# Bias row of the second score product in attention: K-side constant rows filled in the heads phase, and that product taken over all 128 partitions

A Trainium2 kernel in raw Bass, reviewed for correctness before it was run.

## The reference

~~~python
import jax, jax.numpy as jnp
from jax import lax
import numpy as np
D_MODEL = 1024
BATCH = 1
SEQ = 2048
DEPTH = 2
GRID_W = 64
CTX_LEN = 256
HEAD_DIM = 64
N_Q_HEADS = 12
N_KV_HEADS = 4
Q_PER_KV = N_Q_HEADS // N_KV_HEADS
ATTN_W = N_Q_HEADS * HEAD_DIM
KV_W = N_KV_HEADS * HEAD_DIM
ROPE_THETA = 10000.0
ROPE_PAIRS = HEAD_DIM // 4
Q_BLOCK = 128
N_FGROUPS = 4
FGROUP_W = 64
FNET_W = N_FGROUPS * FGROUP_W
EVEN_MIX_W = ATTN_W + FNET_W
EVEN_IN_W = 2 * ATTN_W + 2 * KV_W + 2 * FNET_W
EVEN_SPLITS = [ATTN_W, 2 * ATTN_W, 2 * ATTN_W + KV_W, 2 * ATTN_W + 2 * KV_W, 2 * ATTN_W + 2 * KV_W + FNET_W]
MLSTM_HEADS = 4
MLSTM_HEAD_DIM = 256
MLSTM_W = MLSTM_HEADS * MLSTM_HEAD_DIM
CHUNK = 128
N_GATES = 4 * MLSTM_HEADS
ODD_IN_W = 5 * MLSTM_W + N_GATES
ODD_SPLITS = [MLSTM_W, 2 * MLSTM_W, 3 * MLSTM_W, 4 * MLSTM_W, 5 * MLSTM_W]
N_EVEN = (DEPTH + 1) // 2
N_ODD = DEPTH // 2
ALPHA = (2.0 * DEPTH) ** 0.25
BETA = (8.0 * DEPTH) ** -0.25
EPS = 1e-6
kernel_name = 'hybrid_gqa_fnet_mlstm_prefix_dit'
def layer_norm(x):
    xf = x.astype(jnp.float32)
    mu = jnp.mean(xf, -1, keepdims=True)
    var = jnp.mean(jnp.square(xf - mu), -1, keepdims=True)
    return ((xf - mu) * lax.rsqrt(var + EPS)).astype(x.dtype)
def rms_norm(x, gain):
    xf = x.astype(jnp.float32)
    y = xf * lax.rsqrt(jnp.mean(jnp.square(xf), -1, keepdims=True) + EPS)
    return (y * gain.astype(jnp.float32)).astype(x.dtype)
def axial_rope_tables(n_tokens):
    rows = n_tokens // GRID_W
    row_idx = jnp.repeat(jnp.arange(rows, dtype=jnp.float32), GRID_W)
    col_idx = jnp.tile(jnp.arange(GRID_W, dtype=jnp.float32), rows)
    inv_freq = jnp.power(ROPE_THETA, -jnp.arange(ROPE_PAIRS, dtype=jnp.float32) / ROPE_PAIRS)
    ang = jnp.concatenate([row_idx[:, None] * inv_freq, col_idx[:, None] * inv_freq], axis=-1)
    return jnp.cos(ang), jnp.sin(ang)
def apply_rope(x, cos, sin):
    xf = x.astype(jnp.float32)
    half = HEAD_DIM // 2
    x1, x2 = xf[..., :half], xf[..., half:]
    cs, sn = cos[None, :, None, :], sin[None, :, None, :]
    return jnp.concatenate([x1 * cs - x2 * sn, x1 * sn + x2 * cs], axis=-1).astype(x.dtype)
def attend(q, k, v):
    s = jnp.einsum('bqhgd,bkhd->bhgqk', q, k, preferred_element_type=jnp.float32) * (HEAD_DIM ** -0.5)
    p = jax.nn.softmax(s, axis=-1).astype(v.dtype)
    return jnp.einsum('bhgqk,bkhd->bqhgd', p, v)
def blocked_attention(q, k, v):
    b, t = q.shape[:2]
    nb = t // Q_BLOCK
    qb = q.reshape(b, nb, Q_BLOCK, N_KV_HEADS, Q_PER_KV, HEAD_DIM).transpose(1, 0, 2, 3, 4, 5)
    o = lax.map(lambda qi: attend(qi, k, v), qb)
    return o.transpose(1, 0, 2, 3, 4, 5).reshape(b, t, ATTN_W)
def fourier_mix(u, gain, w_mix):
    un = rms_norm(u, gain).astype(jnp.float32)
    f = jnp.fft.fft2(un, axes=(1, 3), norm='ortho').real.astype(u.dtype)
    return jnp.einsum('btgc,gcd->btgd', f, w_mix)
def mlstm_scan(q, k, v, log_i, log_f, state):
    b, t, h, d = q.shape
    nc = t // CHUNK
    to_chunks = lambda a: a.reshape(b, nc, CHUNK, h, d).transpose(1, 0, 3, 2, 4)
    g_chunks = lambda a: a.reshape(b, nc, CHUNK, h).transpose(1, 0, 3, 2)
    mask = jnp.tril(jnp.ones((CHUNK, CHUNK), dtype=bool))
    def step(carry, inp):
        c_mat, n_vec, m = carry
        qc, kc, vc, li, lf = inp
        cum = jnp.cumsum(lf, axis=-1)
        d_log = jnp.where(mask, cum[..., :, None] - cum[..., None, :] + li[..., None, :], -jnp.inf)
        inter = cum + m[..., None]
        m_t = jnp.maximum(inter, jnp.max(d_log, axis=-1))
        d_w = jnp.exp(d_log - m_t[..., None])
        inter_w = jnp.exp(inter - m_t)
        s = jnp.einsum('bhtd,bhsd->bhts', qc, kc) * d_w
        num = jnp.einsum('bhts,bhse->bhte', s, vc) + inter_w[..., None] * jnp.einsum('bhtd,bhde->bhte', qc, c_mat)
        den = jnp.sum(s, axis=-1) + inter_w * jnp.einsum('bhtd,bhd->bht', qc, n_vec)
        out = num / jnp.maximum(jnp.abs(den), jnp.exp(-m_t))[..., None]
        tot = cum[..., -1]
        w_log = tot[..., None] - cum + li
        m_new = jnp.maximum(tot + m, jnp.max(w_log, axis=-1))
        w = jnp.exp(w_log - m_new[..., None])
        decay = jnp.exp(tot + m - m_new)
        kw = kc * w[..., None]
        c_new = decay[..., None, None] * c_mat + jnp.einsum('bhsd,bhse->bhde', kw, vc)
        n_new = decay[..., None] * n_vec + jnp.sum(kw, axis=2)
        return (c_new, n_new, m_new), out
    state, outs = lax.scan(step, state, (to_chunks(q), to_chunks(k), to_chunks(v), g_chunks(log_i), g_chunks(log_f)))
    return outs.transpose(1, 0, 3, 2, 4).reshape(b, t, h, d), state
def zero_state(b):
    return (jnp.zeros((b, MLSTM_HEADS, MLSTM_HEAD_DIM, MLSTM_HEAD_DIM), jnp.float32),
            jnp.zeros((b, MLSTM_HEADS, MLSTM_HEAD_DIM), jnp.float32),
            jnp.zeros((b, MLSTM_HEADS), jnp.float32))
def bidir_mlstm(q, k, v, gates, state_f, state_b):
    li_f, lf_f, li_b, lf_b = gates
    flip = lambda a: jnp.flip(a, axis=1)
    h_f, end_f = mlstm_scan(q, k, v, li_f, lf_f, state_f)
    h_b, end_b = mlstm_scan(flip(q), flip(k), flip(v), flip(li_b), flip(lf_b), state_b)
    return h_f + flip(h_b), end_f, end_b
def even_mixer(h_lat, h_ctx, w_in, q_gain, k_gain, f_gain, w_fmix, w_out, cos, sin, need_ctx):
    def project(h):
        b, t = h.shape[:2]
        q, ga, k, v, u, gb = jnp.split(h @ w_in, EVEN_SPLITS, axis=-1)
        q = rms_norm(q.reshape(b, t, N_Q_HEADS, HEAD_DIM), q_gain)
        k = rms_norm(k.reshape(b, t, N_KV_HEADS, HEAD_DIM), k_gain)
        return q, ga, k, v.reshape(b, t, N_KV_HEADS, HEAD_DIM), u.reshape(b, t, N_FGROUPS, FGROUP_W), gb
    def merge(a, ga, f, gb):
        b, t = ga.shape[:2]
        y = jnp.concatenate([a * jax.nn.silu(ga), f.reshape(b, t, FNET_W) * jax.nn.silu(gb)], axis=-1)
        return y @ w_out
    qc, gac, kc, vc, uc, gbc = project(h_ctx)
    ql, gal, kl, vl, ul, gbl = project(h_lat)
    ql = apply_rope(ql, cos, sin)
    kl = apply_rope(kl, cos, sin)
    k_all = jnp.concatenate([kc, kl], axis=1)
    v_all = jnp.concatenate([vc, vl], axis=1)
    y_lat = merge(blocked_attention(ql, k_all, v_all), gal, fourier_mix(ul, f_gain, w_fmix), gbl)
    y_ctx = None
    if need_ctx:
        b, t = qc.shape[:2]
        a_ctx = attend(qc.reshape(b, t, N_KV_HEADS, Q_PER_KV, HEAD_DIM), kc, vc).reshape(b, t, ATTN_W)
        y_ctx = merge(a_ctx, gac, fourier_mix(uc, f_gain, w_fmix), gbc)
    return y_lat, y_ctx
def odd_mixer(h_lat, h_ctx, w_in, gate_bias, w_out, need_ctx):
    def project(h):
        b, t = h.shape[:2]
        q, k, v, o, z, g = jnp.split(h @ w_in, ODD_SPLITS, axis=-1)
        heads = lambda a: a.astype(jnp.float32).reshape(b, t, MLSTM_HEADS, MLSTM_HEAD_DIM)
        g = (g.astype(jnp.float32) + gate_bias.astype(jnp.float32)).reshape(b, t, 4, MLSTM_HEADS)
        gates = (g[:, :, 0], jax.nn.log_sigmoid(g[:, :, 1]), g[:, :, 2], jax.nn.log_sigmoid(g[:, :, 3]))
        return heads(q), heads(k) * (MLSTM_HEAD_DIM ** -0.5), heads(v), o, z, gates
    def merge(hsum, o, z):
        b, t = o.shape[:2]
        y = jax.nn.sigmoid(o) * hsum.reshape(b, t, MLSTM_W).astype(o.dtype) * jax.nn.silu(z)
        return y @ w_out
    b = h_lat.shape[0]
    qc, kc, vc, oc, zc, gc = project(h_ctx)
    hc, end_f, end_b = bidir_mlstm(qc, kc, vc, gc, zero_state(b), zero_state(b))
    ql, kl, vl, ol, zl, gl = project(h_lat)
    hl, _, _ = bidir_mlstm(ql, kl, vl, gl, end_f, end_b)
    y_lat = merge(hl, ol, zl)
    y_ctx = merge(hc, oc, zc) if need_ctx else None
    return y_lat, y_ctx
def setup_inputs(seed: int = 0) -> dict:
    key = jax.random.key(seed)
    ks = jax.random.split(key, 17)
    nrm = lambda k, shape, std: jax.random.normal(k, shape, jnp.float32) * std
    lin = jnp.linspace(3.0, 6.0, MLSTM_HEADS, dtype=jnp.float32)
    zer = jnp.zeros((MLSTM_HEADS,), jnp.float32)
    gate_base = jnp.concatenate([zer, lin, zer, lin])
    return {
        'x': nrm(ks[0], (BATCH, SEQ, D_MODEL), 1.0),
        'c': nrm(ks[1], (BATCH, D_MODEL), 1.0),
        'ctx': nrm(ks[2], (BATCH, CTX_LEN, D_MODEL), 1.0),
        'c_ctx': nrm(ks[3], (D_MODEL,), 1.0),
        'ada_w': nrm(ks[4], (DEPTH, D_MODEL, 3 * D_MODEL), 0.5 * D_MODEL ** -0.5),
        'ada_b': nrm(ks[5], (DEPTH, 3 * D_MODEL), 0.02),
        'post_ln_gain': 1.0 + nrm(ks[6], (DEPTH, D_MODEL), 0.02),
        'post_ln_bias': nrm(ks[7], (DEPTH, D_MODEL), 0.02),
        'even_w_in': nrm(ks[8], (N_EVEN, D_MODEL, EVEN_IN_W), D_MODEL ** -0.5),
        'even_q_gain': 1.0 + nrm(ks[9], (N_EVEN, HEAD_DIM), 0.02),
        'even_k_gain': 1.0 + nrm(ks[10], (N_EVEN, HEAD_DIM), 0.02),
        'even_f_gain': 1.0 + nrm(ks[11], (N_EVEN, N_FGROUPS, FGROUP_W), 0.02),
        'even_w_fmix': nrm(ks[12], (N_EVEN, N_FGROUPS, FGROUP_W, FGROUP_W), FGROUP_W ** -0.5),
        'even_w_out': nrm(ks[13], (N_EVEN, EVEN_MIX_W, D_MODEL), BETA * EVEN_MIX_W ** -0.5),
        'odd_w_in': nrm(ks[14], (N_ODD, D_MODEL, ODD_IN_W), D_MODEL ** -0.5),
        'odd_gate_bias': gate_base + nrm(ks[15], (N_ODD, N_GATES), 0.1),
        'odd_w_out': nrm(ks[16], (N_ODD, MLSTM_W, D_MODEL), BETA * MLSTM_W ** -0.5),
    }
def reference(x, c, ctx, c_ctx, ada_w, ada_b, post_ln_gain, post_ln_bias,
              even_w_in, even_q_gain, even_k_gain, even_f_gain, even_w_fmix, even_w_out,
              odd_w_in, odd_gate_bias, odd_w_out):
    n_tokens = x.shape[1]
    cos, sin = axial_rope_tables(n_tokens)
    silu_c = jax.nn.silu(c)
    silu_cc = jax.nn.silu(c_ctx)
    for i in range(DEPTH):
        last = i == DEPTH - 1
        sh_l, sc_l, g_l = jnp.split(silu_c @ ada_w[i] + ada_b[i], 3, axis=-1)
        sh_c, sc_c, g_c = jnp.split(silu_cc @ ada_w[i] + ada_b[i], 3, axis=-1)
        h_lat = layer_norm(x) * (1.0 + sc_l[:, None, :]) + sh_l[:, None, :]
        h_ctx = layer_norm(ctx) * (1.0 + sc_c) + sh_c
        if i % 2 == 0:
            j = i // 2
            y_lat, y_ctx = even_mixer(h_lat, h_ctx, even_w_in[j], even_q_gain[j], even_k_gain[j],
                                      even_f_gain[j], even_w_fmix[j], even_w_out[j], cos, sin, not last)
        else:
            j = i // 2
            y_lat, y_ctx = odd_mixer(h_lat, h_ctx, odd_w_in[j], odd_gate_bias[j], odd_w_out[j], not last)
        x = layer_norm(ALPHA * x + g_l[:, None, :] * y_lat) * post_ln_gain[i] + post_ln_bias[i]
        if not last:
            ctx = layer_norm(ALPHA * ctx + g_c * y_ctx) * post_ln_gain[i] + post_ln_bias[i]
    return x
_drawn_inputs = setup_inputs
def setup_inputs(seed=0):
    import zlib
    import numpy as np
    out = dict(_drawn_inputs(seed))
    spreads = {}
    factors = {'even_q_gain': 8.0, 'even_k_gain': 8.0, 'even_f_gain': 21.807}
    for name, (base, spread) in spreads.items():
        noise = np.random.default_rng([zlib.crc32(name.encode()), seed]).standard_normal(out[name].shape)
        drawn = base * np.exp(spread * noise) if base else spread * noise
        out[name] = __import__('jax').numpy.asarray(drawn.astype(out[name].dtype))
    for name, factor in factors.items():
        out[name] = (out[name] * factor).astype(out[name].dtype)
    return out
~~~

## The kernel before

This version produced NaN or inf:

~~~text
NonfiniteError: dt.float32@ac_st0_set:[[1024, 128], [512, 2], [1, 256]]_acted has 5013 nonfinite elements, 7.64923095703125%
~~~

Parts that the change does not touch are left out, as marked.

~~~python
from contextlib import ExitStack
import numpy as np
import concourse.bass as bass
from concourse import mybir
F32 = mybir.dt.float32
F32R = mybir.dt.float32r
ALU = mybir.AluOpType
ACT = mybir.ActivationFunctionType
AX = mybir.AxisListType
P = 128
D = 1024
KD = D // P
SEQ, CTX = 2048, 256
T = SEQ + CTX
NT = T // P
CT = CTX // P
LT = SEQ // P
GRID_W = 64
HD = 64
NQ, NKV = 12, 4
QPK = NQ // NKV
QW, KVW, FW = NQ * HD, NKV * HD, 256
MH, MD = 4, 256
W0_COLS = 2560
W1_COLS = 5 * D
CH = 512
EPS = 1e-6
ALPHA = 4.0 ** 0.25
MASKED = 1e30
C_QK, C_V, C_U, C_GATE = 0, QW + KVW, QW + 2 * KVW, QW + 2 * KVW + FW
C1_K, C1_V, C1_Q, C1_O, C1_Z = (i * D for i in range(5))
NR = 36
DIR_ROW = (0, 32)
PARTS = ((0, 10), (10, 8))
VW = HD
class Memory:
    def __init__(self, nc):
        self.nc, self.stack, self.all, self.sems = nc, ExitStack(), ExitStack(), []
    def sb(self, name, shape, dt=F32):
        return self.stack.enter_context(self.nc.sbuf_tensor(name, shape, dt))
    def ps(self, name, shape=(P, 512)):
        return self.stack.enter_context(self.nc.psum_tensor(name, list(shape), F32))
    def sem(self, name, count=None):
        new = [self.nc.alloc_semaphore(name if count is None else f"{name}{i}") for i in range(count or 1)]
# ... lines 45 to 65 left out
def modulation(nc, m, a, s, keep):
# ... lines 67 to 82 left out
    NCH = 6
# ... lines 84 to 92 left out
    PER_LAYER = 6
# ... lines 94 to 160 left out
def normalised(nc, m, layer, x_src, mod, h_hi, h_lo, first, count, ident, w_src, wbuf):
# ... lines 162 to 172 left out
    HALF, PIECE = count // 2 - 2, KD // 2
# ... lines 174 to 285 left out
def split_mm(nc, out, s_hi, s_lo, m_hi, m_lo, start, stop):
    nc.tensor.matmul(out, s_hi, m_hi, start=start, stop=False)
    nc.tensor.matmul(out, s_hi, m_lo, start=False, stop=False)
    return nc.tensor.matmul(out, s_lo, m_hi, start=False, stop=stop)
def projected(nc, m, tag, w_src, out, h_hi, h_lo, wbuf, chunks, first, tiles, gates=None, ahead=0):
    wst, whi, wlo = wbuf
    nt = len(tiles)
    NS = nt // 2
# ... lines 294 to 435 left out
def heads(nc, m, a, s, keep, kres, vres):
    NHD = NQ + NKV
# ... lines 438 to 446 left out
    half, eps = m.sb("hd_half", [P, C_GATE // HD]), m.sb("hd_eps", [P, C_GATE // HD])
    prod = m.sb("hd_prod", [P, 4, NHD, 32])
    rot = m.sb("hd_rot", [P, 2, NHD, HD])
    parts = m.sb("hd_parts", [P, NQ + 2 * NKV, P], F32R)
    qt = m.sb("hd_qt", [P, 2, NQ, P], F32R)
    NGR = (NQ + 2 * NKV) // 4
    tp = [m.ps(f"hd_tp{i}") for i in range(NGR)]
    const, ld, ones_done = m.sem("hd_const"), m.sem("hd_ld", 2), m.sem("hd_ones")
    raw_used, un_done = m.sem("hd_raw_used", 2), m.sem("hd_un_done", 2)
    vhi_done, un_half = m.sem("hd_vhi", 2), m.sem("hd_un_half")
    sq_done, ss_done, rs_done, ready = m.sem("hd_sq_done"), m.sem("hd_ss_done"), m.sem("hd_rs_done"), m.sem("hd_ready")
    chain, nrm_done, prod_done, rot_done = (m.sem("hd_" + x) for x in ("chain", "nrm_done", "prod_done", "rot_done"))
    hi_done, lo_done = m.sem("hd_hi_done"), m.sem("hd_lo_done")
    tr_done, tr_out, stored, un_stored = m.sem("hd_tr", NGR), m.sem("hd_tr_out", NGR), m.sem("hd_stored", 2), m.sem("hd_un_stored", 2)
    ident = keep["ident"]
    bq = C_QK + D
    with nc.Block() as block:
        @block.sync
        def _(sp):
            sp.dma_start(gq[:], a["qk_gain"].broadcast_to([P, D])).then_inc(const, 16)
            sp.dma_start(gf[:], a["f_gain"].broadcast_to([P, FW])).then_inc(const, 16)
            with sp.Fori(0, NT // 2) as v:
                for p in range(2):
                    t = 2 * v + p
                    sp.wait_ge(vhi_done[p], v)
                    sp.wait_ge(raw_used[p], v)
                    sp.wait_ge(un_done[p], v)
                    sp.dma_start(raw[:, p, :], s["proj0"][bass.ds(t * P, P), 0:C_GATE]).then_inc(ld[p], 16)
                    sp.dma_start(rope[:, p], a["rope"][bass.ds(t * P, P)]).then_inc(ld[p], 16)
        @block.scalar
        def _(act):
            def squares(n, p, v):
                act.wait_ge(ld[p], 32 * v + 32)
                act.wait_ge(ss_done, n)
                nc.scalar.activation(sq[:], raw[:, p, :], ACT.Square).then_inc(sq_done, 1)
            def values_high(n, p, v):
                nc.scalar.activation(vres[:, n, :, 0:HD], raw[:, p, C_V:C_U].rearrange("p (h d) -> p h d", d=HD), ACT.Copy).then_inc(vhi_done[p], 1)
            def high_part(n, p, v):
                for g in range(NGR):
                    act.wait_ge(tr_done[g], n)
                act.wait_ge(rot_done, n + 1)
                nc.scalar.activation(parts[:, 0:NHD, 0:HD], rot[:, p], ACT.Copy).then_inc(hi_done, 1)
                nc.scalar.activation(parts[:, NQ:NHD, HD:P], rot[:, p, NQ:NHD, :], ACT.Copy).then_inc(hi_done, 1)
            def out_of_psum(n, p, v):
                for g in range(NGR):
                    act.wait_ge(tr_done[g], n + 1)
                    if g == 0:
                        act.wait_ge(stored[p], 16 * v)
                    rows = slice(0, HD if g == 4 else P)
                    src = tp[g][rows].rearrange("p (h n) -> p h n", n=P)
                    dst = qt[:, p, 4 * g:4 * g + 4, :] if g < 3 else kres[rows, 4 * (g - 3):4 * (g - 3) + 4, bass.ds(n * P, P)]
                    nc.scalar.activation(dst, src, ACT.Copy).then_inc(tr_out[g], 1)
                for g in range(3):
                    act.wait_ge(tr_out[g], n + 1)
                act.dma_start(s["q"][:, :, bass.ds(n * P, P)].rearrange("h p n -> p h n"), qt[:, p].bitcast(F32)).then_inc(stored[p], 16)
                act.wait_ge(un_done[p], v + 1)
                act.dma_start(s["un"][bass.ds(n * P, P), :], un[:, p, :]).then_inc(un_stored[p], 16)
            def before():
                squares(0, 0, 0)
                values_high(0, 0, 0)
                squares(1, 1, 0)
            def body(n, p, v):
                high_part(n, p, v)
                tile(squares, NT, n, p, v, 2)
                tile(values_high, NT, n, p, v, 1)
                out_of_psum(n, p, v)
            over_turns(act, NT, before, body)
            for p in range(2):
                act.wait_ge(stored[p], 16 * (NT // 2))
                act.wait_ge(un_stored[p], 16 * (NT // 2))
        @block.gpsimd
        def _(pool):
            nc.gpsimd.memset(half[:], -0.5).then_inc(ready, 1)
            nc.gpsimd.memset(eps[:], HD * EPS).then_inc(ready, 1)
            pool.wait_ge(ready, 2)
            pool.wait_ge(const, 34)
            with pool.Fori(0, NT // 2) as v:
                for p in range(2):
                    n = 2 * v + p
                    pool.wait_ge(ss_done, n + 1)
                    nc.gpsimd.tensor_tensor(rs[:], ss[:], eps[:], ALU.add).then_inc(ready, 1)
                    pool.wait_ge(ready, n + 3)
                    nc.gpsimd.tensor_tensor(rs[:], rs[:], half[:], ALU.pow).then_inc(rs_done, 1)
                    pool.wait_ge(rs_done, n + 1)
                    pool.wait_ge(un_stored[p], 16 * v)
                    nc.gpsimd.tensor_tensor(un[:, p].rearrange("p (h d) -> p h d", d=HD), raw[:, p, C_U:C_GATE].rearrange("p (h d) -> p h d", d=HD),
                                            rs[:, C_U // HD:].unsqueeze(2).broadcast_to([P, FW // HD, HD]), ALU.mult).then_inc(un_half, 1)
                    pool.wait_ge(nrm_done, n + 1)
                    pool.wait_ge(rot_done, n)
                    nc.gpsimd.tensor_tensor(prod[:, 2], nrm[:, :, 32:64], rope[:, p, 1, :].unsqueeze(1).broadcast_to([P, NHD, 32]), ALU.mult).then_inc(prod_done, 1)
                    nc.gpsimd.tensor_tensor(prod[:, 3], nrm[:, :, 32:64], rope[:, p, 0, :].unsqueeze(1).broadcast_to([P, NHD, 32]), ALU.mult).then_inc(prod_done, 1)
                    pool.wait_ge(un_half, n + 1)
                    nc.gpsimd.tensor_tensor(un[:, p], un[:, p], gf[:], ALU.mult).then_inc(un_done[p], 1)
        @block.vector
        def _(dve):
            dve.wait_ge(const, 32)
            nc.vector.tensor_scalar(gq[:, QW:], gq[:, QW:], float(HD) ** 0.5, None, ALU.mult).then_inc(const, 1)
            nc.vector.tensor_scalar(gf[:], gf[:], float(HD) ** 0.5, None, ALU.mult).then_inc(const, 1)
            dve.wait_ge(const, 34)
            K = 3
            def sums(n, p, v):
                dve.wait_ge(sq_done, n + 1)
                dve.wait_ge(rs_done, n)
                nc.vector.tensor_reduce(ss[:], sq[:].rearrange("p (h d) -> p h d", d=HD), AX.X, ALU.add).then_inc(ss_done, 1)
            def norms(n, p, v):
                c = Steps(dve, chain, n * K)
                dve.wait_ge(rs_done, n + 1)
                dve.wait_ge(prod_done, 2 * n)
                c.did(nc.vector.tensor_tensor(nrm[:], raw[:, p, 0:bq].rearrange("p (h d) -> p h d", d=HD), rs[:, 0:NHD].unsqueeze(2).broadcast_to([P, NHD, HD]), ALU.mult))
                c.wait()
                nc.vector.tensor_tensor(nrm[:], nrm[:], gq[:].rearrange("p (h d) -> p h d", d=HD), ALU.mult).then_inc(nrm_done, 1)
                dve.wait_ge(nrm_done, n + 1)
                c.did(nc.vector.tensor_tensor(prod[:, 0], nrm[:, :, 0:32], rope[:, p, 0, :].unsqueeze(1).broadcast_to([P, NHD, 32]), ALU.mult))
                nc.vector.tensor_tensor(prod[:, 1], nrm[:, :, 0:32], rope[:, p, 1, :].unsqueeze(1).broadcast_to([P, NHD, 32]), ALU.mult).then_inc(raw_used[p], 1)
            def rotation(n, p, v):
                dve.wait_ge(chain, n * K + 2)
                dve.wait_ge(raw_used[p], v + 1)
                dve.wait_ge(prod_done, 2 * n + 2)
                nc.vector.tensor_tensor(rot[:, p, :, 0:32], prod[:, 0], prod[:, 2], ALU.subtract).then_inc(chain, 1)
                nc.vector.tensor_tensor(rot[:, p, :, 32:64], prod[:, 1], prod[:, 3], ALU.add).then_inc(rot_done, 1)
            def low_part(n, p, v):
                dve.wait_ge(hi_done, 2 * n + 2)
                dve.wait_ge(rot_done, n + 1)
                nc.vector.tensor_tensor(parts[:, 0:NQ, HD:P], rot[:, p, 0:NQ, :], parts[:, 0:NQ, 0:HD].bitcast(F32), ALU.subtract).then_inc(lo_done, 1)
                for i in range(2):
                    nc.vector.tensor_tensor(parts[:, NHD:, i * HD:(i + 1) * HD], rot[:, p, NQ:NHD, :], parts[:, NQ:NHD, 0:HD].bitcast(F32), ALU.subtract).then_inc(lo_done, 1)
            def before():
                sums(0, 0, 0)
                norms(0, 0, 0)
            def body(n, p, v):
                tile(sums, NT, n, p, v, 1)
                rotation(n, p, v)
                tile(norms, NT, n, p, v, 1)
                low_part(n, p, v)
            over_turns(dve, NT, before, body)
        @block.tensor
        def _(pe):
            with pe.Fori(0, NT // 2) as v:
                for p in range(2):
                    n = 2 * v + p
                    pe.wait_ge(lo_done, 3 * n + 3)
                    for g in range(NGR):
                        pe.wait_ge(tr_out[g], n)
                        for i in range(4):
                            tr = nc.tensor.transpose(tp[g][:, i * P:(i + 1) * P], parts[:, 4 * g + i, :].bitcast(F32), ident[:])
                        tr.then_inc(tr_done[g], 1)
def attention(nc, m, a, s, keep, kres, vres, tag, q0, nq, nb, nk):
    W = nq * P
    NP, NB = nk // 2, QPK * nb
    LAT = NP > 1
    TOTAL = NKV * NB
    RING, QB = 6, 2 if LAT else TOTAL
    U = 3 if LAT else 1
    C = NP // U
    SL = 384 if LAT else nk * P
    NX = nq * nk * P // (2 * SL)
    SLOTS = ((0, 4), (4, 9), (9, 12)) if LAT else ((0, 0),)
    qa, qb = m.sb(tag + "qa", [P, QB, W], F32R), m.sb(tag + "qb", [P, QB, W], F32R)
    e = m.sb(tag + "e", [P, RING, 2, W])
    mx = m.sb(tag + "mx", [P, NX if LAT else nq])
    negm = m.sb(tag + "negm", [P, QB, nq], F32R)
    acc_d, acc_p = m.sb(tag + "acc_d", [P, 2, W]), m.sb(tag + "acc_p", [P, 2, W])
    asum, ot = m.sb(tag + "asum", [P, 2, W]), m.sb(tag + "ot", [P, 2, W])
    rden = m.sb(tag + "rden", [P, nq])
    o = m.sb(tag + "o", [P, 2, nq, HD])
    fold, ones = m.sb(tag + "fold", [P, P]), m.sb(tag + "ones", [P, 1])
    st = [m.ps(tag + f"st{i}", (P, 2, 512)) for i in range(2)]
    sx = m.ps(tag + "sx", (P, 2, 512))
    acc, fo = m.ps(tag + "acc"), m.ps(tag + "fo")
    fold_ld, ones_done, zero_done = m.sem(tag + "fold_ld"), m.sem(tag + "ones"), m.sem(tag + "zero")
    q_ld, row_ld = m.sem(tag + "q_ld", QB), m.sem(tag + "row_ld", QB)
    sx_mm, sx_max, negm_done = m.sem(tag + "sx_mm"), m.sem(tag + "sx_max"), m.sem(tag + "negm")
    st_mm, e_done, pv_mm = m.sem(tag + "st_mm"), m.sem(tag + "e"), m.sem(tag + "pv_mm")
    add_d, add_p, comb_done, asum_done = (m.sem(tag + x) for x in ("add_d", "add_p", "comb", "asum"))
    ot_done, fold_mm, rden_done, o_done = (m.sem(tag + x) for x in ("ot", "fold_mm", "rden", "o"))
    stored = m.sem(tag + "stored", 2)
    fixed = lambda n: isinstance(n, int)
    def over_blocks(eng, body):
        if not LAT:
            for n in range(TOTAL):
                body(n // NB, n, n, n, (n + 1) // NB)
            return
        V = NB // 2
        for g in range(NKV):
            lead = 1 if g == 0 else 0
            for p in range(2 * lead):
                body(g, p, p, 0, g)
            with eng.Fori(lead, V - 1) as v:
                for p in range(2):
                    body(g, v * 2 + (NB * g + p), p, v + V * g, g)
            for p in range(2):
# ... lines 638 to 642 left out
    with nc.Block() as block:
        @block.sync
        def _(sp):
            sp.dma_start(fold[:], a["fold"]).then_inc(fold_ld, 16)
            def load(n, p):
                h = n // nb
                cols = bass.ds((q0 + (n % nb) * nq) * P, W)
                sp.dma_start(qa[:, p, :].bitcast(F32), s["q"][bass.ds(h, 1), :, cols].rearrange("h p n -> p (h n)")).then_inc(q_ld[p], 16)
                sp.dma_start(qb[0:HD, p, :].bitcast(F32), s["q"][bass.ds(h, 1), 0:HD, cols].rearrange("h p n -> p (h n)")).then_inc(q_ld[p], 16)
            def row(n, p):
                sp.wait_ge(negm_done, n + 1)
                if fixed(n) and n == 0:
                    sp.wait_ge(zero_done, 1)
                for i in range(nq):
                    sp.dma_start(qb[HD:HD + 1, p, i * P:(i + 1) * P].bitcast(F32), negm[:, p, i:i + 1].bitcast(F32)).then_inc(row_ld[p], 16)
            def store(n, p):
                sp.wait_ge(o_done, n + 1)
# ... lines 660 to 709 left out
        def _(pool):
            nc.gpsimd.memset(ones[:], 1.0).then_inc(ones_done, 1)
            def sums(n, p):
                pool.wait_ge(e_done, n * NP + 6)
# ... lines 714 to 731 left out
        @block.vector
        def _(dve):
            V = nc.vector
            V.memset(qb[HD:P].bitcast(F32), 0.0).then_inc(zero_done, 1)
            def maxima(n, p, x):
                dve.wait_ge(sx_mm, n * NX + x + 1)
                if x == 0 and not (fixed(n) and n == 0):
                    dve.wait_ge(negm_done, n)
                if LAT:
                    V.tensor_reduce(mx[:, x:x + 1], sx[:, :, 0:SL], AX.XY, ALU.max).then_inc(sx_max, 1)
                else:
                    V.tensor_reduce(mx[:], sx[:, :, 0:SL], AX.X, ALU.max).then_inc(sx_max, 1)
            def bias(n, p, v):
                dve.wait_ge(sx_max, (n + 1) * NX)
                if not (fixed(n) and n < QB):
                    dve.wait_ge(row_ld[p], v * (16 * nq))
                V.tensor_reduce(negm[:, p, :], mx[:].rearrange("p (s c) -> p s c", s=nq), AX.X, ALU.max, negate=True).then_inc(negm_done, 1)
            def add(n, p, i):
                j = (1, 3, 4, 6, 7)[i]
                dve.wait_ge(e_done, n * NP + j + 1)
                if i == 0:
                    if not (fixed(n) and n == 0):
                        dve.wait_ge(comb_done, n)
                    V.tensor_tensor(acc_d[:], e[:, pair(p, 0)], e[:, pair(p, 1)], ALU.add).then_inc(add_d, 1)
                else:
                    dve.wait_ge(add_d, n * 5 + i)
                    V.tensor_tensor(acc_d[:], acc_d[:], e[:, pair(p, j)], ALU.add).then_inc(add_d, 1)
            def norm(n, p, v):
                dve.wait_ge(fold_mm, n + 1)
                V.reciprocal(rden[:], fo[:, 0:nq * (HD + 1)].rearrange("p (s d) -> p s d", s=nq)[:, :, HD]).then_inc(rden_done, 1)
                dve.wait_ge(rden_done, n + 1)
                if not (fixed(n) and n < 2):
                    dve.wait_ge(stored[p % 2], v * 16)
                V.tensor_tensor(o[:, p % 2], fo[:, 0:nq * (HD + 1)].rearrange("p (s d) -> p s d", s=nq)[:, :, 0:HD],
                                rden[:].unsqueeze(2).broadcast_to([P, nq, HD]), ALU.mult).then_inc(o_done, 1)
            def body(g, n, p, v, nxt):
                started = not (fixed(n) and n == 0)
                if not LAT:
                    dve.wait_ge(e_done, n + 1)
                    if n >= 2:
                        dve.wait_ge(fold_mm, n - 1)
                    V.tensor_tensor(asum[:, p % 2, :], e[:, pair(p, 0), 0, :], e[:, pair(p, 0), 1, :], ALU.add).then_inc(asum_done, 1)
                    if started:
                        norm(n - 1, p - 1, (n - 1) // 2)
                    return
                for u in range(U):
                    if u == 0 and started:
                        add(n - 1, 1 - p, 3)
                        add(n - 1, 1 - p, 4)
                    if u == 1:
                        add(n, p, 0)
                    if u == 2:
                        add(n, p, 1)
                        add(n, p, 2)
                        if started:
                            norm(n - 1, 1 - p, v - 1 + p)
                    if nxt is not None:
                        for x in range(*SLOTS[u]):
                            maxima(n + 1, 1 - p, x)
                if nxt is not None:
                    bias(n + 1, 1 - p, v + p)
            for n in range(1 if LAT else TOTAL):
                for x in range(NX):
                    maxima(n, n, x)
                bias(n, n, 0)
            over_blocks(dve, body)
            if LAT:
                add(TOTAL - 1, 1, 3)
                add(TOTAL - 1, 1, 4)
            norm(TOTAL - 1, TOTAL - 1, (TOTAL - 1) // 2)
        @block.tensor
        def _(pe):
            mm = nc.tensor.matmul
            def high_scores(n, p, v, g, x):
                if x == 0:
                    pe.wait_ge(q_ld[p], (v + 1) * 32 if LAT else 32)
                if not (fixed(n) and n == 0 and x == 0):
                    pe.wait_ge(sx_max, n * NX + x)
                for h in range(2):
                    if LAT:
                        i, lo = x // (NX // nq), (2 * (x % (NX // nq)) + h) * SL
                    else:
                        i, lo = h, 0
                    y = mm(sx[:, h, 0:SL], qa[:, p, i * P:(i + 1) * P], kres[:, g, lo:lo + SL], start=True, stop=True)
                y.then_inc(sx_mm, 1)
            def scores(g, n, p, v, j):
                k = n * NP + j
                if j == 0:
                    pe.wait_ge(row_ld[p], (v + 1) * (16 * nq) if LAT else 16 * nq)
                if not (fixed(k) and k < 2):
                    pe.wait_ge(e_done, k - 1)
                dst = st[(NP * p + j) % 2]
                for t in range(2):
                    keys = slice((2 * j + t) * P, (2 * j + t + 1) * P)
                    mm(dst[:, t, 0:W], kres[:, g, keys], qa[:, p, :], start=True, stop=False)
                    y = mm(dst[:, t, 0:W], kres[0:64, NKV + g, keys], qb[0:64, p, :], start=False, stop=True)
                y.then_inc(st_mm, 1)
            def values(g, n, p, j):
                pe.wait_ge(e_done, n * NP + j + 1)
                if j == 0 and not (fixed(n) and n == 0):
                    pe.wait_ge(ot_done, n)
                for t in range(2):
                    y = mm(acc[t * HD:(t + 1) * HD, 0:W], vres[:, 2 * j + t, g, :], e[:, pair(p, j), t, :], start=(j == 0), stop=(j == NP - 1))
                y.then_inc(pv_mm, 1)
            def folded(n, p):
                pe.wait_ge(ot_done, n + 1)
                pe.wait_ge(asum_done, n + 1)
                if not (fixed(n) and n == 0):
                    pe.wait_ge(o_done, n)
                for i in range(nq):
                    at, cols = i * (HD + 1), slice(i * P, (i + 1) * P)
                    mm(fo[:, at:at + HD], ot[:, p % 2, cols], fold[:, 0:HD], start=True, stop=True)
                    y = mm(fo[:, at + HD:at + HD + 1], asum[:, p % 2, cols], ones[:], start=True, stop=True)
                y.then_inc(fold_mm, 1)
            def body(g, n, p, v, nxt):
                started = not (fixed(n) and n == 0)
                last_g = (n - 1) // NB if fixed(n) else g
                if not LAT:
                    scores(g, n, p, 0, 0)
                    if started:
                        values(last_g, n - 1, p - 1, 0)
                    if n >= 2:
                        folded(n - 2, p - 2)
                    return
                for u in range(U):
                    if u == 0 and started:
                        for j in range(NP - C, NP):
                            values(last_g, n - 1, 1 - p, j)
                    if u:
                        for j in range((u - 1) * C, u * C):
                            values(g, n, p, j)
                    at = SLOTS[u][0]
                    for c in range(C):
                        if nxt is not None:
                            high_scores(n + 1, 1 - p, v + p, nxt, at + c)
                        scores(g, n, p, v, u * C + c)
                    if u < 2 and nxt is not None:
                        high_scores(n + 1, 1 - p, v + p, nxt, at + C)
                    if u == 1:
                        if started:
                            folded(n - 1, 1 - p)
                        if nxt is not None:
                            high_scores(n + 1, 1 - p, v + p, nxt, at + C + 1)
            pe.wait_ge(fold_ld, 16)
            pe.wait_ge(ones_done, 1)
            for n in range(1 if LAT else TOTAL):
                for x in range(NX):
                    high_scores(n, n, 0, n // NB, x)
            over_blocks(pe, body)
            n = TOTAL - 1
            if LAT:
                for j in range(NP - C, NP):
                    values(NKV - 1, n, 1, j)
                folded(n, 1)
            else:
                values(NKV - 1, n, n, 0)
                folded(n - 1, n - 1)
                folded(n, n)
class OutWeights:
    def __init__(self, nc, m, layer, w):
        tag = f"ow{layer}_"
        self.nc, self.w, self.tag = nc, w, tag
        self.whi, self.wlo = m.sb(tag + "whi", [P, KD, D], F32R), m.sb(tag + "wlo", [P, KD, D], F32R)
        self.wst = m.sb(tag + "wst", [P, D])
    def signals(self, m):
        self.ld, self.hi, self.lo = (m.sem(self.tag + x) for x in ("ld", "hi", "lo"))
    def load(self, eng, k):
        eng.wait_ge(self.lo, k)
        eng.dma_start(self.wst[:], self.w[bass.ds(k * P, P), :]).then_inc(self.ld, 16)
    def high_part(self, act, k):
        act.wait_ge(self.ld, k * 16 + 16)
        self.nc.scalar.activation(self.whi[:, k, :], self.wst[:], ACT.Copy).then_inc(self.hi, 1)
    def low_part(self, pool, k):
        pool.wait_ge(self.hi, k + 1)
        self.nc.gpsimd.tensor_tensor(self.wlo[:, k, :], self.wst[:], self.whi[:, k, :].bitcast(F32), ALU.subtract).then_inc(self.lo, 1)
def fourier(nc, m, a, s, keep, out_weights):
    jobs = ((0, CT, "dft_ctx"), (CT, LT, "dft_lat"))
    H = LT // 2
    u = m.sb("fo_u", [P, NT, FW])
    ev, od = m.sb("fo_ev", [P, H - 1, FW]), m.sb("fo_od", [P, H - 1, FW])
    z = m.sb("fo_z", [P, H + 1 + 2, 3, FW])
    tabs = [m.sb("fo_" + name, [P, 2, R, P]) for _, R, name in jobs]
    head_tab, mix = m.sb("fo_head", [P, 2, P]), m.sb("fo_mix", [P, 2, P])
    g12 = m.sb("fo_g", [P, 2, 2, P])
    yt = m.sb("fo_yt", [P, 2, 4, P])
    o = m.sb("fo_o", [P, 2, FW])
    pg, py, po = m.ps("fo_pg"), [m.ps(f"fo_py{i}") for i in range(2)], [m.ps(f"fo_po{i}") for i in range(2)]
    ld, chain, z_done = m.sem("fo_ld"), m.sem("fo_chain"), m.sem("fo_z_done")
    g_mm, g_done = m.sem("fo_g_mm"), m.sem("fo_g_done")
    y_mm, y_out, o_mm, o_out, stored = m.sem("fo_y_mm"), m.sem("fo_y_out"), m.sem("fo_o_mm"), m.sem("fo_o_out"), m.sem("fo_stored", 2)
    out_weights.signals(m)
    outs = [(j, R, r, (H + 1 + r if j == 0 else min(r, R - r)), j == 1 and r > H) for j, (_, R, _) in enumerate(jobs) for r in range(R)]
    with nc.Block() as block:
# ... lines 925 to 985 left out
        def _(pe):
            pe.wait_ge(ld, 80)
            for c in range(2):
                for h in range(2):
                    mm = nc.tensor.matmul(pg[:, (2 * c + h) * P:(2 * c + h + 1) * P], head_tab[:, c, :], mix[:, h, :], start=True, stop=True)
            mm.then_inc(g_mm, 1)
            pe.wait_ge(z_done, 1)
# ... lines 993 to 1002 left out
            for n, (j, R, r, slot, conj) in enumerate(outs):
# ... lines 1004 to 1009 left out
                for h in range(2):
                    cols = slice(h * P, (h + 1) * P)
                    for c, terms in enumerate((((re, co), (im, si)), ((re, si), (nim, co)))):
                        if j == 0:
                            terms = terms[:1]
                        dst = py[n % 2][:, (2 * h + c) * P:(2 * h + c + 1) * P]
                        for i, (lhs, rhs) in enumerate(terms):
                            mm = nc.tensor.matmul(dst, lhs[:, cols], rhs, start=(i == 0), stop=(i == len(terms) - 1))
                mm.then_inc(y_mm, 1)
                if n:
                    mixed(n - 1)
            mixed(len(outs) - 1)
def mixer_out(nc, m, a, s, keep, layer, out, out_weights):
# ... lines 1023 to 1025 left out
    N = NT - t0
    whi, wlo = out_weights.whi, out_weights.wlo
    x_src = a["x"] if L0 else s["x1"]
    NIN = 2 if L0 else 4
# ... lines 1030 to 1049 left out
    with nc.Block() as block:
# ... lines 1051 to 1131 left out
        def _(dve):
            dve.wait_ge(const, 16 * (4 if L0 else 3))
            K = 3
# ... lines 1135 to 1202 left out
def gate_rows(nc, m, a, keep, graw, mrow, cols, dec):
    R = NR
# ... lines 1205 to 1216 left out
    FW_, BW_ = slice(0, 32), slice(32, R)
# ... lines 1218 to 1220 left out
    with nc.Block() as block:
# ... lines 1222 to 1229 left out
        def _(act):
# ... lines 1231 to 1234 left out
            nc.scalar.activation(tmp[:], tmp[:], ACT.Ln, bias=1.0).then_inc(s_done, 1)
            for n, (dst, sc) in enumerate(((arrs[0][64:64 + R, :], 1.0), (arrs[1][0:R, :], 1.0), (arrs[1][64:64 + R, :], -1.0), (decr[0:R, :], 1.0))):
                act.wait_ge(diff_done, n + 1)
                nc.scalar.activation(dst, dst, ACT.Exp, scale=sc).then_inc(s_done, 1)
        @block.vector
        def _(dve):
# ... lines 1241 to 1244 left out
            V = nc.vector
# ... lines 1246 to 1258 left out
            do(V.tensor_tensor_scan(cmax[BW_, ::-1], neg[BW_, ::-1], arrs[0][BW_, ::-1], -MASKED, ALU.add, ALU.max))
            for dst, src in ((tot, cum), (amax, cmax)):
                do(V.tensor_copy(dst[FW_, :], src[FW_, P - 1::P]))
                do(V.tensor_copy(dst[BW_, :], src[BW_, 0::P]))
            for dst, src in ((tot_t, tot), (amax_t, amax)):
                do(V.tensor_copy(dst[FW_, :], src[FW_, :]))
                do(V.tensor_copy(dst[BW_, 0:CT], src[BW_, CT - 1::-1]))
                do(V.tensor_copy(dst[BW_, CT:NT], src[BW_, NT - 1:CT - 1:-1]))
            do(V.tensor_tensor_scan(m_t[:], amax_t[:], tot_t[:], 0.0, ALU.max, ALU.add))
            do(V.memset(m_in_t[:, 0:1], 0.0))
# ... lines 1269 to 1290 left out
        def _(pe):
# ... lines 1292 to 1304 left out
            for r in range(2 * MH):
                mm = nc.tensor.matmul(pd[:, r * NT:(r + 1) * NT], sel[:, r, :], decr[:], start=True, stop=True)
            mm.then_inc(d_mm, 1)
def mlstm(nc, m, a, s, keep, mrow, cols, dec, out_weights):
    VC = MD + 2
    kb = m.sb("ml_k", [P, 2, 2, D])
    vb = m.sb("ml_v", [P, 2, 2, MH, VC])
    qb = m.sb("ml_q", [P, 2, 2, D])
    qkt = m.sb("ml_qkt", [P, 2, 4, P])
    ccol = m.sb("ml_ccol", [P, 2, 2, 2, 4, MH])
# ... lines 1315 to 1331 left out
    U = [(p, d, hh) for p in range(2) for d in range(2) for hh in range(MH)]
    NU = len(U)
    TURNS = LT // 2
# ... lines 1335 to 1338 left out
    with nc.Block() as block:
        @block.sync
        def _(sp):
# ... lines 1342 to 1344 left out
            def load(d, p, c, with_q):
# ... lines 1346 to 1348 left out
                if with_q:
                    sp.dma_start(qb[:, d, p, :], s["proj1"][rows, C1_Q:C1_Q + D]).then_inc(ld[d][p], 16)
            for p in range(2):
                for d in range(2):
                    load(d, p, ctx_chunk(p, d), False)
            with sp.Fori(0, TURNS) as v:
                out_weights.load(sp, v)
                for p in range(2):
                    for d in range(2):
                        sp.wait_ge(up_done, NU * v + p * 2 * MH + (d + 1) * MH)
                        load(d, p, chunk(v, p, d), True)
        @block.gpsimd
        def _(pool):
# ... lines 1362 to 1416 left out
        def _(dve):
            V = nc.vector
# ... lines 1419 to 1471 left out
        def _(pe):
            mm = nc.tensor.matmul
            def update(u, base):
# ... lines 1475 to 1477 left out
                for k in range(2):
                    x = mm(pup[:, k, 0:VC], kb[:, d, p, hh * MD + k * P:hh * MD + (k + 1) * P], vw[:, u % 2, :], start=True, stop=True)
                x.then_inc(up_mm, 1)
            for u in range(NU):
                update(u, 0)
            pe.wait_ge(const, 32)
            with pe.Fori(0, TURNS) as v:
                b = NU * v
                def turned(u):
                    p, d, hh = U[u]
                    pe.wait_ge(ld[d][p], 48 * v + 80)
                    pe.wait_ge(tr_out, b + max(u - 1, 0))
                    for k, src in enumerate((qb, qb, kb, kb)):
                        x = nc.tensor.transpose(tp[u % 2][:, k * P:(k + 1) * P], src[:, d, p, hh * MD + (k % 2) * P:hh * MD + (k % 2 + 1) * P], keep["ident"][:])
                    x.then_inc(tr_done, 1)
                def scores(u):
# ... lines 1494 to 1499 left out
                    pe.wait_ge(dw_done, b + u)
                    mm(pmx[:, 0:P], sel[:, d * MH + hh, :], mrow[:, bass.ds(chunk(v, p, d) * P, P)], start=True, stop=False)
                    mm(pmx[:, 0:P], keep["ident"][:], mask[:, d, :], start=False, stop=True).then_inc(mx_mm, 1)
                def outputs(u):
                    p, d, hh = U[u]
                    pe.wait_ge(sw_done, b + u + 1)
                    pe.wait_ge(total_done, b + u)
                    mm(pin[:, 0:VC], sw[:, u % 2, :], vb[:, d, p, hh, :], start=True, stop=True).then_inc(in_mm, 1)
                    pe.wait_ge(inter_done, b + u)
                    pe.wait_ge(up_done, b + NU + max(u - 2 * MH + 1, 0) if u >= 2 * MH else b + u + 2 * MH + 1)
# ... lines 1510 to 1522 left out
def laid_out(x, c, ctx, c_ctx, ada_w, ada_b, post_ln_gain, post_ln_bias, even_w_in, even_q_gain, even_k_gain,
# ... lines 1524 to 1533 left out
    a["w0"] = np.concatenate([q, k, v, u, ga, gb], 1)
    a["qk_gain"] = np.concatenate([even_q_gain] * NQ + [even_k_gain] * NKV, 1)
    a["f_gain"] = even_f_gain.reshape(1, FW)
    mix = np.zeros((2, P, P), even_w_fmix.dtype)
# ... lines 1538 to 1551 left out
def tables():
# ... lines 1553 to 1562 left out
    for name, length in (("dft_lat", SEQ), ("dft_ctx", CTX)):
        R = length // P
# ... lines 1565 to 1578 left out
def program(nc, a, out):
    m = Memory(nc)
    dram = lambda name, shape: nc.dram_tensor(name, list(shape), F32, kind="Internal").ap()
# ... lines 1582 to 1593 left out
    for name, shape in (("mod", [P, 2, 2, NT, KD]), ("ident", [P, P])):
        keep[name] = m.all.enter_context(nc.sbuf_tensor("keep_" + name, shape, F32))
# ... lines 1596 to 1602 left out
    projections(nc, m, a, s, keep, 0, None)
    kres, vres = m.sb("kres", [P, 2 * NKV, T], F32R), m.sb("vres", [P, NT, NKV, VW])
    attention_stack, m.stack = m.stack, ExitStack()
    heads(nc, m, a, s, keep, kres, vres)
    m.end()
    attention(nc, m, a, s, keep, kres, vres, "ac_", 0, CT, 1, CT)
    m.end()
    attention(nc, m, a, s, keep, kres, vres, "al_", CT, 4, LT // 4, NT)
    m.end()
    attention_stack.close()
# ... lines 1613 to 1634 left out
def kernel(**inputs):
    from concourse import bacc
    from concourse.bass_utils import run_bass_kernel_spmd
    arrays = {**laid_out(**inputs), **tables()}
    nc = bacc.Bacc("TRN2", target_bir_lowering=False, num_devices=1)
    feed = {f"in_{n}": v for n, v in arrays.items()}
    aps = {n: nc.dram_tensor(f"in_{n}", v.shape, mybir.dt.from_np(v.dtype), kind="ExternalInput").ap() for n, v in arrays.items()}
    out = nc.dram_tensor("out_0", (1, SEQ, D), F32, kind="ExternalOutput").ap()
# ... lines 1643 to 1646 left out
~~~

## The change

The row maximum of the scores is subtracted inside the score matmul itself. The negated maximum is placed in partition 64 of `qb`, and the matching partition of the low-part key tensor holds ones. The heads phase now fills partitions 64 to 127 of `kres[:, NKV:]` with zeros and then sets partition 64 to one. The second score matmul contracts over all 128 partitions, so each score reaches the exponential already shifted by its query's maximum.

~~~diff
--- before.py
+++ after.py
@@ -538,8 +538,11 @@
                     pool.wait_ge(un_half, n + 1)
                     nc.gpsimd.tensor_tensor(un[:, p], un[:, p], gf[:], ALU.mult).then_inc(un_done[p], 1)
         @block.vector
         def _(dve):
+            nc.vector.memset(kres[HD:P, NKV:, :].bitcast(F32), 0.0).then_inc(ones_done, 1)
+            dve.wait_ge(ones_done, 1)
+            nc.vector.memset(kres[HD:HD + 1, NKV:, :].bitcast(F32), 1.0).then_inc(ones_done, 1)
             dve.wait_ge(const, 32)
             nc.vector.tensor_scalar(gq[:, QW:], gq[:, QW:], float(HD) ** 0.5, None, ALU.mult).then_inc(const, 1)
             nc.vector.tensor_scalar(gf[:], gf[:], float(HD) ** 0.5, None, ALU.mult).then_inc(const, 1)
             dve.wait_ge(const, 34)
@@ -823,9 +826,9 @@
                 dst = st[(NP * p + j) % 2]
                 for t in range(2):
                     keys = slice((2 * j + t) * P, (2 * j + t + 1) * P)
                     mm(dst[:, t, 0:W], kres[:, g, keys], qa[:, p, :], start=True, stop=False)
-                    y = mm(dst[:, t, 0:W], kres[0:64, NKV + g, keys], qb[0:64, p, :], start=False, stop=True)
+                    y = mm(dst[:, t, 0:W], kres[:, NKV + g, keys], qb[:, p, :], start=False, stop=True)
                 y.then_inc(st_mm, 1)
             def values(g, n, p, j):
                 pe.wait_ge(e_done, n * NP + j + 1)
                 if j == 0 and not (fixed(n) and n == 0):
~~~

## The check

The check is the build for the chip, then a run in the instruction-level simulator with its race detector on. The run must end, and the outputs must be finite and agree with the reference within bounds. The ways it can end:

A. it passes
B. a data race: two accesses to the same memory (SBUF, PSUM or DRAM) that nothing orders, a PSUM bank conflict among them
C. a semaphore race: a wait that different increments can meet, or an increment or clear that is not ordered with a wait and can change what the wait sees
D. deadlock or hang: instructions wait on each other for ever, whether the build finds the cycle, the simulator stops, or the run times out
E. NaN or inf turns up in an output or on the way
F. wrong values: finite, but they differ from the reference by more than the check allows
G. a read of memory that was never written or still holds another tile's data, or an access out of bounds
H. the build refuses the kernel: no space, an operand or instruction that the hardware rules do not allow, or a check of the builder such as low-precision accumulation
I. the chip stops the program with an error

## The review, before the run

**Why the earlier run overflowed.** The q and k gains are about 8, so a score is about 512·cos θ, with a spread near 64. An unshifted `exp` overflows above 88, or about 1.4 spreads, which is roughly 8 % of elements. The report says 7.65 % at `ac_st0`. The old product stopped at partition 63 and never touched `qb[64]`, where the negated maximum lies. The new product adds `1.0 * negm`.

**kres, partitions 64–127, groups 4–7.**
- The heads phase drains PSUM with `rows = slice(0, HD if g == 4 else P)`. ScalarE therefore writes only partitions 0–63 of groups 4–7, and the g = 3 copy goes to groups 0–3.
- The memsets are the only writers of the upper half, and nothing overlaps them across engines.
- They cover all 2304 columns of all four groups, so no NaN is left for the wider read.
- The two memsets overlap each other on partition 64. `dve.wait_ge(ones_done, 1)` orders them.
- `ones_done` is already allocated as `hd_ones` and has no other user in the visible heads code. It counts 1, then 2, and its one wait is for 1.
- The reader is PE in the attention blocks, behind the end of the heads block. ScalarE's last `kres` copies depend on the same boundary.

**qb, partitions 64–127.** This region is newly read, so its ordering matters most.
- `V.memset(qb[HD:P]...)` zeroes every slot and raises `zero_done`. SP waits for it before the first `row`, and later rows follow in SP order.
- `scores` waits on `row_ld[p]` for `16 * nq`, scaled by `v + 1` in the latent pass. That covers all `nq` row DMAs and, through SP, the memset.
- The q load writes `qb[0:HD]` only, so it is disjoint from the memset.

**Reuse of qb in the latent pass (QB = 2).**
- `row(n)` overwrites partition 64 of the slot that `scores(n-2)` read. It waits for `negm_done >= n + 1`.
- That needs all twelve maxima of block n, hence `sx_mm` from `high_scores(n, 11)`.
- PE issues those in body n-1, after every score of block n-2. The Trainium skill's TensorE page says matmuls complete in program order, so the old reads are finished.
- `negm` itself is protected by the `row_ld` wait in `bias`.

**Context pass counts.** NP = 1, TOTAL = QB = 12, NX = 1, so no `qb` slot is reused. All maxima and biases precede the DVE block loop. `norm(n-1)` needs `folded(n-1)` in PE body n+1, which needs `o_done >= n-1` from DVE body n-1. There is no cycle, and the change adds no cross-engine wait.

**Shapes and banks.** Stationary [128, 128] and moving [128, W], with W = 256 or 512, give one bank per output. `st` takes 4 banks, `sx` 2, and `acc` and `fo` 1 each, which makes 8. The start and stop flags are unchanged. The memsets start at partition 64 and cover 64 partitions and 1 partition.

**Numerics.**
- The first product gives khi·qhi + khi·qlo. The second gives klo·qhi plus the bias; partitions 65–127 contribute 0·0.
- One and zero are exact in F32R.
- Rounding `negm` to F32R shifts all keys of one query equally and cancels in the softmax.
- The maximum comes from the high keys only, so the exponent can pass zero slightly, which is harmless.
- The scale is right: `rs` carries 1/8 and only the key gain is multiplied by 8.

**Least trusted place.** The F32 bitcast memset now feeds an F32R matmul, and a builder check on unrounded producers could object. `qa` and `qb` were already fed by bitcast DMAs and the previous version built, so the risk is small. Code after the first exponential was not reached by the last run and part of it is not shown, so some risk of wrong values or a race remains there.

A 0.83, B 0.04, C 0.01, D 0.02, E 0.02, F 0.04, G 0.01, H 0.02, I 0.01

Forecast: A.

## The result

The version gave wrong values.

~~~text
output 0 (1, 2048, 1024): relative error 3.963e-02 (under 2e-2 is asked for); farthest at (0, 1721, 647): -3.0573055744171143 for -0.11174115538597107
~~~

## The repair

A later version passed the same check. Against the failing version:

~~~diff
--- before.py
+++ after.py
@@ -625,21 +625,21 @@
     stored = m.sem(tag + "stored", 2)
     fixed = lambda n: isinstance(n, int)
     def over_blocks(eng, body):
         if not LAT:
             for n in range(TOTAL):
                 body(n // NB, n, n, n, (n + 1) // NB)
             return
         V = NB // 2
         for g in range(NKV):
-            lead = 1 if g == 0 else 0
-            for p in range(2 * lead):
-                body(g, p, p, 0, g)
+            lead = 2 if g == 0 else 1
+            for x in range(2 * lead):
+                body(g, NB * g + x, x % 2, V * g + x // 2, g)
             with eng.Fori(lead, V - 1) as v:
                 for p in range(2):
                     body(g, v * 2 + (NB * g + p), p, v + V * g, g)
             for p in range(2):
                 n = NB * g + NB - 2 + p
                 body(g, n, p, n // 2, g + p if n < TOTAL - 1 else None)
     use = lambda n, v: (v if LAT else 0)
     pair = lambda p, j: (NP * p + j) % RING
     prev_p = lambda p, back: (p - back) % 2 if LAT else p - back
~~~

## Why

**The fault.** It is not in the lines of the change. It is in how PE picks the value group at the seam between two key/value groups in the latent pass. The lines are `last_g = (n - 1) // NB if fixed(n) else g` in PE's `body`, and `lead = 1 if g == 0 else 0` in `over_blocks`.

PE defers the last part of each block's value product to the next block: `for j in range(NP - C, NP): values(last_g, n - 1, 1 - p, j)`. If `n` is a Python integer, the group of block n-1 is computed from its number. If `n` is a loop value, the code falls back on `g`, the group of block n. That is right only when both blocks lie in one group.

**The count.** The latent call has nq = 4, nb = LT // 4 = 4 and nk = 18. So NB = 12, V = 6, NP = 9, U = 3 and C = 3. For g = 1, 2, 3 the lead is 0, so `eng.Fori(lead, V - 1)` begins at v = 0. With p = 0 that trip has n = 12g, a loop value: blocks 12, 24 and 36. There `fixed(n)` is false and `last_g` is g, but block n-1 belongs to group g-1.

PE therefore multiplies the probabilities of blocks 11, 23 and 35 by the next group's values for j = 6, 7, 8, which are key tiles 12 to 17. For those blocks j = 0 to 5 used the right group, and the denominator comes from `e` and does not involve `vres`. The result is finite and wrong. The wrong group leaves nothing unordered in the printed code: its semaphore waits count blocks, turns, slots and steps, and none depends on `last_g`.

**The message.** Blocks 11, 23 and 35 are heads 2, 5 and 8 (`h = n // nb`). Each has n % nb = 3, so the queries start at tile 2 + 12 = 14, which is latent token 1536, and run to 2047. The farthest error, at token 1721, lies in that range. This agrees with the account but does not prove it, since the second layer mixes tokens. The size 3.963e-02 was not derived.

**What the change did.** The earlier run stopped on nonfinite elements in the context pass, so that run did not check this seam. With the bias row working, the outputs are finite. The change's lines stay as they are in the passing version.

**The repair.** `lead = 2 if g == 0 else 1`, together with `body(g, NB * g + x, x % 2, V * g + x // 2, g)`, peels the first two blocks of every group out of the loop. Block 12g now has an integer n, so `last_g` is (12g - 1) // 12 = g - 1. The loop for g > 0 starts at v = 1, where block n-1 is always in group g. This cures the fault: the operand is right, and the version passed the check.

The lead of 2 for g = 0 has no part in the cure that the printed lines show. It peels blocks 2 and 3, where `g` was already right. In the printed DVE and PE code, the only wait that this drops is `norm`'s wait for a count of 0. Whether omitted bodies of other engines need it, the evidence does not settle. A version with only the g > 0 lead raised to 1 was not run.

## On a chip

The chip would multiply by the same wrong `vres` group in the same blocks, because that group is an operand of the issued matmuls and no timing is involved. This rests on the code.

## The review in hindsight

The review chose A and gave F 0.04. It followed the changed lines well: the `kres` fill, the `qb` ordering and the row counts stand, and the passing version keeps them.

What was missing is a trace behind its close, which was right as far as it went: "Code after the first exponential was not reached by the last run and part of it is not shown, so some risk of wrong values or a race remains there." It named the unverified region and stopped. The lines that decide the matter were printed: PE's `values(last_g, n - 1, 1 - p, j)`, the definition of `last_g`, and the `lead` and `eng.Fori(lead, V - 1)` lines of `over_blocks`.

The review traced slot and semaphore reuse across blocks in the latent pass, but never the group index. Nothing in it asks whether block n-1 has the group of block n. Evaluating `last_g` at g = 1, v = 0, p = 0 gives 1 for block 11, where 11 // 12 is 0.

The place it trusted least, the bitcast memset, caused no trouble.

## What to carry to other kernels

When a change cures an early NaN, the code behind the failing point may be checked for the first time, so trace that code as if it were new. In a software pipeline that finishes item n-1 while working on item n, evaluate every index of the deferred work at the first trip of each outer group. A fallback such as `if fixed(n) else g` needs a check that the rolled loop never starts on a group's first item. Semaphores keyed on item and slot do not reveal a wrong operand index.
